# A change to a kernel

A Trainium2 kernel in Tile. Each change is traced through the code before it is run; then its result is given, and at the end why.

## The inputs

From the reference program:

~~~python
D_MODEL = 1024
BATCH = 1
SEQ = 1024
DEPTH = 2
HEAD_DIM = 64
A_HEADS = 4
A_QK_DIM = HEAD_DIM // 2
B_HEADS = 6
B_PATTERNS = ((128, 1), (512, 4), (2048, 16))
C_HEADS = 6
C_KV_HEADS = 2
C_HALF_WINDOW = 128
C_BLOCK = 128
Q_BLOCK = 128
N_ATTN_HEADS = A_HEADS + B_HEADS + C_HEADS
FFN_HIDDEN = -(-(8 * D_MODEL) // (3 * 256)) * 256
LN_EPS = 1e-5
NEG = -1e30
A_Q = A_HEADS * 2 * A_QK_DIM
A_K = A_HEADS * 2 * A_QK_DIM
A_V = A_HEADS * HEAD_DIM
B_Q = B_HEADS * HEAD_DIM
B_K = B_HEADS * HEAD_DIM
B_V = B_HEADS * HEAD_DIM
C_Q = C_HEADS * HEAD_DIM
C_K = C_KV_HEADS * HEAD_DIM
C_V = C_KV_HEADS * HEAD_DIM
IN_SPLITS = (A_Q, A_K, A_V, B_Q, B_K, B_V, C_Q, C_K, C_V)
IN_WIDTH = A_Q + A_K + A_V + B_Q + B_K + B_V + C_Q + C_K + C_V
VALUE_SLOTS = (2, 5, 8)
kernel_name = "hybrid_diff_dilated_swa_deepnorm_encoder"
_drawn_inputs = setup_inputs
def setup_inputs(seed: int = 0) -> dict:
    key = jax.random.key(seed)
    ks = jax.random.split(key, 13)
    beta = (8 * DEPTH) ** -0.25
    f32 = jnp.float32
    x = jax.random.normal(ks[0], (BATCH, SEQ, D_MODEL), f32)
    c = jax.random.normal(ks[1], (BATCH, D_MODEL), f32)
    w_ada = jax.random.normal(ks[2], (DEPTH, D_MODEL, 6 * D_MODEL), f32) * (0.1 * D_MODEL ** -0.5)
    b_ada = 0.02 * jax.random.normal(ks[3], (DEPTH, 6 * D_MODEL), f32)
    col_scale = np.ones((IN_WIDTH,), np.float32)
    off = 0
    for i, w in enumerate(IN_SPLITS):
        if i in VALUE_SLOTS:
            col_scale[off:off + w] = beta
        off += w
    w_in = jax.random.normal(ks[4], (DEPTH, D_MODEL, IN_WIDTH), f32) * (D_MODEL ** -0.5) * jnp.asarray(col_scale)
    lam = 0.1 * jax.random.normal(ks[5], (DEPTH, 4, A_QK_DIM), f32)
    subln_g = 1.0 + 0.02 * jax.random.normal(ks[6], (DEPTH, HEAD_DIM), f32)
    sink = 0.5 * jax.random.normal(ks[7], (DEPTH, C_HEADS), f32)
    w_out = jax.random.normal(ks[8], (DEPTH, D_MODEL, D_MODEL), f32) * (D_MODEL ** -0.5) * beta
    ln_g = 1.0 + 0.02 * jax.random.normal(ks[9], (DEPTH, 2, D_MODEL), f32)
    ln_b = 0.02 * jax.random.normal(ks[10], (DEPTH, 2, D_MODEL), f32)
    w_gu = jax.random.normal(ks[11], (DEPTH, D_MODEL, 2 * FFN_HIDDEN), f32) * (D_MODEL ** -0.5) * beta
    w_down = jax.random.normal(ks[12], (DEPTH, FFN_HIDDEN, D_MODEL), f32) * (FFN_HIDDEN ** -0.5) * beta
    return {"x": x, "c": c, "w_ada": w_ada, "b_ada": b_ada, "w_in": w_in, "lam": lam,
            "subln_g": subln_g, "sink": sink, "w_out": w_out, "ln_g": ln_g, "ln_b": ln_b,
            "w_gu": w_gu, "w_down": w_down}
def setup_inputs(seed=0):
    import zlib
    import numpy as np
    out = dict(_drawn_inputs(seed))
    spreads = {}
    factors = {'b_ada': 2.805, 'subln_g': 8.0, 'sink': 28.276}
    for name, (base, spread) in spreads.items():
        noise = np.random.default_rng([zlib.crc32(name.encode()), seed]).standard_normal(out[name].shape)
        drawn = base * np.exp(spread * noise) if base else spread * noise
        out[name] = __import__('jax').numpy.asarray(drawn.astype(out[name].dtype))
    for name, factor in factors.items():
        out[name] = (out[name] * factor).astype(out[name].dtype)
    return out
~~~

## The kernel

This version passes the check below. Parts that the changes do not touch are left out, as marked.

~~~python
import math
from contextlib import ExitStack
import numpy as np
import concourse.bass as bass
import concourse.tile as tile
from concourse import mybir
F32 = mybir.dt.float32
F32R = mybir.dt.float32r
F16 = mybir.dt.float16
I32 = mybir.dt.int32
AF = mybir.ActivationFunctionType
ALU = mybir.AluOpType
PSUM = bass.MemoryType.PSUM
DRAM = bass.MemoryType.DRAM
T = 1024
D = 1024
P = 128
NCH = 8
FH = 2816
NF = FH // P
DEPTH = 2
EPS = 1e-5
ALPHA = (2 * DEPTH) ** 0.25
BIG = 1e30
SLOPES = [float(np.float32(2.0 ** (-8.0 * i / 16))) for i in range(1, 17)]
SL_C = SLOPES[:6]
SL_A = SLOPES[6:10]
SL_B = SLOPES[10:]
C_ID, C_QS, C_BLK, C_D, C_DC = 0, 128, 136, 138, 138 + 1920
# ... lines 30 to 32 left out
C_ALL = C_I2 + 512
def const_table():
# ... lines 35 to 51 left out
    for jt in range(2):
        d = np.abs(p + 128 * jt - np.arange(256)[None])
        n = (d <= 64).astype(int) + (d % 4 == 0)
        t[:, C_D23 + 256 * jt:C_D23 + 256 * jt + 256] = np.where(n > 0, 4.0 * d, BIG)
        t[:, C_I2 + 256 * jt:C_I2 + 256 * jt + 256] = n == 2
    return t
class Trunk:
    def __init__(self, ctx, tc, x, c, w_ada, b_ada, w_in, lam, subln_g, sink, w_out, ln_g, ln_b, w_gu, w_down, ct, out):
# ... lines 60 to 63 left out
        pool = lambda n, **k: ctx.enter_context(tc.tile_pool(name=n, bufs=1, **k))
        self.cp = pool("const")
        self.sb = pool("work")
        self.reg = None
        self.ps = pool("ps", space=PSUM)
        self.dr = pool("scratch", space=DRAM)
        self.n = 0
        self.pending = []
    BUFS = dict(H=16, O=16, X=8, E=3, raw=3, wh=2, wl=2, ST=4, BE=8, CE=4, tab=1, V1=1, V2=1, bias=1, S=2, TA=2, MM=2)
    def t(self, tag, shape=(P, 1024), dt=F32):
        self.n += 1
        pool = self.ps if tag in ("S", "TA", "MM") else self.reg if tag in ("H", "BE", "CE", "tab", "V1", "V2", "bias") else self.sb
        return pool.tile(list(shape), dt, tag=tag, name=f"{tag}_{self.n}", bufs=self.BUFS[tag])
    def region(self):
        if self.reg is not None:
            self.reg.release()
        self.n += 1
        self.reg = self.tc.alloc_tile_pool(name=f"reg{self.n}", bufs=1, side="right", reuse_waits="tile")
    def small(self, shape, tag, bufs=2, dt=F32):
        self.n += 1
        return self.sb.tile(list(shape), dt, tag=tag, name=f"{tag}_{self.n}", bufs=bufs)
    def const(self, shape, name, dt=F32):
        return self.cp.tile(list(shape), dt, tag=name, name=name)
    def split(self, hi, lo, src):
        self.nc.scalar.copy(hi, src)
        self.nc.vector.tensor_tensor(out=lo, in0=src, in1=hi.bitcast(F32), op=ALU.subtract)
    def setup(self):
        nc = self.nc
# ... lines 92 to 103 left out
        ps = self.t("MM", (P, 512))
# ... lines 105 to 107 left out
        self.vec, self.der, self.lamneg, self.sinkb, self.subg = [], [], [], [], []
        for l in range(DEPTH):
# ... lines 110 to 124 left out
            g1 = self.const([P, 1], f"subgs{l}")
            nc.vector.tensor_scalar(out=g1, in0=g0, scalar1=1.0 - linit, scalar2=None, op0=ALU.mult)
            self.subg.append(g1)
            sk = self.const([P, 6], f"sink{l}")
            nc.sync.dma_start(sk, self.sink[l:l + 1, :].to_broadcast([P, 6]))
            self.sinkb.append(sk)
            lm = self.t("E", (P, 128))
            nc.sync.dma_start(lm, self.lam[l:l + 1].rearrange("o a b -> o (a b)").to_broadcast([P, 128]))
            lmv = lm.rearrange("p (a b c) -> p a b c", a=2, b=2)
            pr = self.t("E", (P, 2, 32))
            nc.vector.tensor_tensor(out=pr, in0=lmv[:, :, 0], in1=lmv[:, :, 1], op=ALU.mult)
            dot = self.small([P, 2], "lamd", 1)
            nc.vector.tensor_reduce(out=dot, in_=pr, axis=mybir.AxisListType.X, op=ALU.add)
            ex = self.small([P, 2], "lame", 1)
            nc.scalar.activation(ex, dot, AF.Exp)
            ln = self.const([P, 1], f"lamneg{l}")
            nc.vector.scalar_tensor_tensor(out=ln, in0=ex[:, 1:2], scalar=-linit, in1=ex[:, 0:1], op0=ALU.add, op1=ALU.subtract)
            self.lamneg.append(ln)
    def mod_block(self, l, b):
        nc = self.nc
        acc = self.t("ST", (P, 512))
        for k in range(NCH):
            raw = self.t("ST", (P, 512))
            nc.sync.dma_start(raw, self.w_ada[l, k * P:(k + 1) * P, b * 512:(b + 1) * 512])
            if k == 0:
                nc.vector.tensor_scalar(out=acc, in0=raw, scalar1=self.csil[:, 0:1], scalar2=None, op0=ALU.mult)
            else:
                nc.vector.scalar_tensor_tensor(out=acc, in0=raw, scalar=self.csil[:, k:k + 1], in1=acc, op0=ALU.mult, op1=ALU.add)
        self.pending.append((l, b, acc))
    def mod_finish(self):
        for a in self.pending:
            self.mod_columns(*a)
        self.pending = []
    def mod_columns(self, l, b, acc):
        nc = self.nc
        ps = self.t("MM", (P, 512))
        for j in range(4):
            nc.tensor.matmul(ps[:, j:j + 1], acc[:, j * P:(j + 1) * P], self.ones[:, 0:1], start=True, stop=True)
        d = self.der[l][:, b * 4:b * 4 + 4]
        v = self.vec[l][:, b * 4:b * 4 + 4]
        if b // 2 in (0, 3):
            nc.vector.tensor_tensor(out=d, in0=ps[:, :4], in1=v, op=ALU.add)
        else:
            nc.vector.scalar_tensor_tensor(out=d, in0=ps[:, :4], scalar=1.0, in1=v, op0=ALU.add, op1=ALU.add)
            if b // 2 in (2, 5):
                nc.vector.tensor_scalar(out=d, in0=d, scalar1=1.0 / ALPHA, scalar2=None, op0=ALU.mult)
    def load_w(self, src, kt):
        nc = self.nc
        wh, wl = self.t("wh", dt=F32R), self.t("wl", dt=F32R)
        for k in range(0, kt, 4):
            n = min(4, kt - k)
            raw = self.t("raw", (P, 512))
            nc.sync.dma_start(raw[:, :n * P].rearrange("p (k m) -> p k m", m=P), src[k * P:(k + n) * P].rearrange("(k p) m -> p k m", p=P))
            with self.tc.high_priority():
                self.split(wh[:, k * P:(k + n) * P], wl[:, k * P:(k + n) * P], raw[:, :n * P])
        return [a[:, :kt * P].rearrange("p (k m) -> p k m", m=P) for a in (wh, wl)]
    def proj(self, ps, w, a, half):
        nc = self.nc
        wh, wl = w
        sl = slice(half * 512, half * 512 + 512)
        n = len(a)
        for k, (ah, al) in enumerate(a):
            nc.tensor.matmul(ps, wh[:, k], ah[:, sl], start=k == 0, stop=False)
            nc.tensor.matmul(ps, wh[:, k], al[:, sl], start=False, stop=False)
            nc.tensor.matmul(ps, wl[:, k], ah[:, sl], start=False, stop=k == n - 1)
    def rsqrt(self, v, w):
        nc = self.nc
        y = self.small([P, w], "rsy", 2)
        nc.vector.tensor_scalar(out=y.bitcast(I32), in0=v.bitcast(I32), scalar1=-0.5, scalar2=1597463007.0, op0=ALU.mult, op1=ALU.add)
        for _ in range(3):
            a = self.small([P, w], "rsa", 2)
            nc.vector.tensor_tensor(out=a, in0=y, in1=y, op=ALU.mult)
            nc.vector.scalar_tensor_tensor(out=a, in0=a, scalar=-0.5, in1=v, op0=ALU.mult, op1=ALU.mult)
            z = self.small([P, w], "rsy", 2)
            nc.vector.scalar_tensor_tensor(out=z, in0=a, scalar=1.5, in1=y, op0=ALU.add, op1=ALU.mult)
            y = z
        return y
    def modulate(self, X, H, l, b, half):
        nc = self.nc
        sl = slice(half * 512, half * 512 + 512)
        d = self.der[l]
        for k in range(NCH):
            h = self.t("ST", (P, 512))
            nc.gpsimd.tensor_scalar(out=h, in0=X[k][:, sl], scalar1=d[:, (b + 1) * 8 + k:(b + 1) * 8 + k + 1],
                                    scalar2=d[:, b * 8 + k:b * 8 + k + 1], op0=ALU.mult, op1=ALU.add)
            self.split(H[k][0][:, sl], H[k][1][:, sl], h)
    def add_sum(self, acc, X, d, half):
        sl = slice(half * 512, half * 512 + 512)
        if d == 1:
            acc.append(self.t("ST", (P, 512)))
            self.nc.gpsimd.tensor_tensor(out=acc[0], in0=X[0][:, sl], in1=X[1][:, sl], op=ALU.add)
        elif d > 1:
            self.nc.gpsimd.tensor_tensor(out=acc[0], in0=acc[0], in1=X[d][:, sl], op=ALU.add)
    def layer_norm(self, X, l, i, half, acc):
        nc = self.nc
        sl = slice(half * 512, half * 512 + 512)
# ... lines 221 to 248 left out
    def group_a(self, l, H, outs):
# ... lines 250 to 258 left out
        keep = self.dr.tile([4, 2, P, T], F32, name=f"ka{self.n}", tag=f"ka{self.n}")
        VT = [[self.t("O", dt=F32R).rearrange("p (b h c) -> p b h c", b=4, h=2) for _ in range(2)] for _ in range(2)]
        for half in range(2):
# ... lines 262 to 289 left out
        for j in range(2):
            V = VT[j]
            stacks = []
            for m in range(4):
                Q, K = self.t("X", dt=F32R), self.t("X", dt=F32R)
# ... lines 295 to 300 left out
            for r in range(2):
                a = 2 * j + r
                m_a = SL_A[a]
                for g in range(4):
                    pt = [[self.t("O", dt=F32R).rearrange("p (k q) -> p k q", q=256) for _ in range(2)] for _ in range(2)]
                    for qi in range(2):
# ... lines 307 to 309 left out
                        for m in range(2):
                            Q, K = stacks[2 * r + m]
                            S = self.t("S")
# ... lines 313 to 325 left out
                        for kh in range(2):
# ... lines 327 to 330 left out
                            p3 = ps.rearrange("p (k q) -> p k q", q=P)
                            qs = slice(qi * P, qi * P + P)
                            self.split(pt[kh][0][:, :, qs], pt[kh][1][:, :, qs], p3)
                    av = self.t("TA", (P, 512))
                    n = 0
                    for kh in range(2):
                        for b in range(4):
                            for s in range(2):
                                nc.tensor.matmul(av[:, :256], V[kh][:, b, r, :], pt[kh][s][:, b, :], start=n == 0, stop=n == 15)
                                n += 1
                    own, oth = (slice(0, 64), slice(64, 128)) if r == 0 else (slice(64, 128), slice(0, 64))
                    tmp = self.small([P, 256], "fold", 1)
                    nc.scalar.copy(tmp[own], av[oth, :256])
                    nc.vector.tensor_tensor(out=raw[own, g * 256:g * 256 + 256], in0=av[own, :256], in1=tmp[own], op=ALU.add)
            oh, ol = self.t("O", dt=F32R), self.t("O", dt=F32R)
            outs.append((oh, ol))
            for half in range(2):
                sl = slice(half * 512, half * 512 + 512)
                sq = self.t("E", (P, 512))
                nc.scalar.activation(sq, raw[:, sl], AF.Square)
                ms = self.t("MM", (P, 512))
                for b in range(4):
                    nc.tensor.matmul(ms[:, 2 * b:2 * b + 2], sq[:, b * P:(b + 1) * P], self.blk, start=True, stop=True)
                le = self.small([P, 4, 2], "Ale")
                lv = L0[:, 2 * j:2 * j + 2, 4 * half:4 * half + 4].rearrange("p h b -> p b h")
                nc.vector.scalar_tensor_tensor(out=le, in0=lv, scalar=EPS, in1=lv, op0=ALU.mult, op1=ALU.mult)
                v = self.small([P, 8], "Av")
                nc.vector.tensor_tensor(out=v, in0=ms[:, :8], in1=le.rearrange("p b h -> p (b h)"), op=ALU.add)
                rr = self.rsqrt(v, 8)
                rb = self.t("TA", (P, 512))
                for b in range(4):
                    for r in range(2):
                        nc.tensor.matmul(rb[64 * r:64 * r + 64, b * P:(b + 1) * P], rr[:, 2 * b + r:2 * b + r + 1].to_broadcast([P, 64]), self.ident, start=True, stop=True)
                nc.vector.scalar_tensor_tensor(out=raw[:, sl], in0=raw[:, sl], scalar=self.subg[l], in1=rb, op0=ALU.mult, op1=ALU.mult)
                self.split(oh[:, sl], ol[:, sl], raw[:, sl])
    def project_bc(self, l, H, kqk, kv):
        nc = self.nc
        for j in (9, 12, 13, 0, 3, 6, 10, 1, 4, 7, 11, 2, 5, 8):
# ... lines 369 to 394 left out
    def fetch(self, src, tag="X"):
        t = self.t(tag)
        self.nc.sync.dma_start(t, src)
        return t
    def stack_q(self, src, r, tag):
        out = []
        for u in range(2):
            t = self.t(tag, dt=F32R)
            self.nc.sync.dma_start(t.bitcast(F32), src[u, 64 * r:64 * r + 64].rearrange("(o p) t -> o p t", o=1).to_broadcast([2, 64, T]))
            out.append(t)
        return out
    def stack_k(self, src, r, tag):
        t = self.t(tag, dt=F32R)
        self.nc.sync.dma_start(t.bitcast(F32), src[:, 64 * r:64 * r + 64])
        return t
    def scores(self, out, Q, K):
        self.nc.tensor.matmul(out, Q[0], K, start=True, stop=False)
        self.nc.tensor.matmul(out, Q[1], K, start=False, stop=True)
    def transpose_pv(self, av, e, blocks, r, flip):
        nc = self.nc
        ps = self.t("TA", (P, 512))
        pt = self.t("ST", (P, 512))
        for b, (v, c0, c1) in enumerate(blocks):
            nc.tensor.transpose(ps[:c1 - c0, b * P:b * P + P], e[:, c0:c1], self.ident)
        cp = nc.scalar.copy if flip else nc.vector.tensor_copy
        if all(c1 - c0 == P for _, c0, c1 in blocks):
            cp(pt[:, :len(blocks) * P], ps[:, :len(blocks) * P])
        else:
            for b, (v, c0, c1) in enumerate(blocks):
                cp(pt[:c1 - c0, b * P:b * P + P], ps[:c1 - c0, b * P:b * P + P])
        for b, (v, c0, c1) in enumerate(blocks):
            kk = slice(0, c1 - c0)
            nc.tensor.matmul(av, v[kk], pt[kk, b * P:b * P + P], start=b == 0, stop=b == len(blocks) - 1)
    def groups_bc(self, l, kqk, kv):
        nc = self.nc
        tab = self.t("tab", (P, 1664))
        nc.sync.dma_start(tab, self.ct[:, C_DC:C_DC + 1664])
        self.dc, self.d1, self.d23, self.i2 = tab[:, 0:384], tab[:, 384:640], tab[:, 640:1152], tab[:, 1152:1664]
        vc = self.fetch(kv[3].rearrange("(b p) f -> p b f", p=P)).rearrange("p (b f) -> p b f", f=P)
        kc = {}
        ob, oc = [], []
        for j in range(3):
            S = self.b_scores(l, j, kqk, kv)
            oc.append(self.c_pair(l, j, kqk, kc, vc))
            ob.append(self.b_values(l, j, *S))
        return ob + oc
    def c_pair(self, l, j, kqk, kc, vc):
        nc = self.nc
        oh, ol = self.t("O", dt=F32R), self.t("O", dt=F32R)
        av = [self.t("MM", (P, 512)) for _ in range(2)]
        for r in range(2):
            h = 2 * j + r
            m_h, kv = SL_C[h], h // 3
            if kv not in kc:
                kc[kv] = self.stack_k(kqk[9], kv, "X")
            Q = self.stack_q(kqk[6 + j], r, "E")
            mn, ls = self.small([P, 8], "Cmn"), self.small([P, 8], "Cls")
            sk, rc = self.small([P, 8], "Csk"), self.small([P, 8], "Crc")
            nsk = self.small([P, 1], "Cns")
            nc.vector.tensor_scalar(out=nsk, in0=self.sinkb[l][:, h:h + 1], scalar1=-1.0, scalar2=None, op0=ALU.mult)
            for i2 in range(4):
                S = self.t("S").rearrange("p (u k) -> p u k", u=2)
                e = self.t("CE", (P, 2, 384))
                for u in range(2):
                    i = i2 * 2 + u
                    k0, k1 = max(0, i - 1) * P, min(8, i + 2) * P
                    c0 = k0 - (i - 1) * P
                    cs = slice(c0, c0 + k1 - k0)
                    self.scores(S[:, u, cs], [q[:, i * P:(i + 1) * P] for q in Q], kc[kv][:, k0:k1])
                    nc.vector.tensor_tensor_reduce(out=e[:, u, cs], in0=S[:, u, cs], in1=self.dc[:, cs], op0=ALU.add, op1=ALU.min,
                                                   scale=m_h, scalar=nsk, accum_out=mn[:, i:i + 1])
                    nc.scalar.activation(e[:, u, cs], e[:, u, cs], AF.Exp, bias=mn[:, i:i + 1], scale=-1.0, accum_out=ls[:, i:i + 1])
                ii = slice(2 * i2, 2 * i2 + 2)
                nc.scalar.activation(sk[:, ii], mn[:, ii], AF.Exp, bias=self.sinkb[l][:, h:h + 1])
                nc.vector.tensor_tensor(out=sk[:, ii], in0=sk[:, ii], in1=ls[:, ii], op=ALU.add)
                nc.vector.reciprocal(rc[:, ii], sk[:, ii])
                for u in range(2):
                    i = i2 * 2 + u
                    bl = [b for b in range(3) if 0 <= i - 1 + b < 8]
                    cs = slice(bl[0] * P, bl[-1] * P + P)
                    nc.gpsimd.tensor_scalar(out=e[:, u, cs], in0=e[:, u, cs], scalar1=rc[:, i:i + 1], scalar2=1.0, op0=ALU.mult, op1=ALU.mult)
                    self.transpose_pv(av[i // 4][64 * r:64 * r + 64, (i % 4) * P:(i % 4 + 1) * P], e[:, u],
                                      [(vc[:, i - 1 + b, 64 * kv:64 * kv + 64], b * P, b * P + P) for b in bl], r, i % 2)
        for half in range(2):
            sl = slice(half * 512, half * 512 + 512)
            self.split(oh[:, sl], ol[:, sl], av[half])
        return oh, ol
    def b_scores(self, l, j, kqk, kv):
        nc = self.nc
        V1 = self.t("V1", (P, 9, P))
        nc.sync.dma_start(V1[0:64, 0], kv[j, 0:64])
        nc.sync.dma_start(V1[:, 1:8], kv[j, 64:960].rearrange("(b p) f -> p b f", p=P))
        nc.sync.dma_start(V1[0:64, 8], kv[j, 960:1024])
        V2 = self.t("V2", (P, 2, 4, P))
        for jt in range(2):
            nc.sync.dma_start(V2[:, jt], kv[j, 512 * jt:512 * jt + 512].rearrange("(p c) f -> p c f", c=4))
        own = [self.small([P, 2, 8, 2], f"Bst{s}") for s in range(2)]
        E1, E2 = [], []
        for r in range(2):
            m_h = SL_B[2 * j + r]
            Q = self.stack_q(kqk[j], r, "X")
            K = self.stack_k(kqk[3 + j], r, "X")
            qc = [q.rearrange("f (j p c) -> f c j p", j=2, c=4) for q in Q]
            kcl = K.rearrange("f (j c) -> f c j", c=4)
            bias = self.t("bias", (P, 512))
            nc.vector.scalar_tensor_tensor(out=bias, in0=self.i2, scalar=-math.log(2.0) / m_h, in1=self.d23, op0=ALU.mult, op1=ALU.add)
            e1, e2 = [], []
            for g in range(2):
                S = self.t("S").rearrange("p (u k) -> p u k", u=4)
                e = self.t("BE").rearrange("p (u k) -> p u k", u=4)
                e1.append(e)
                for u in range(4):
                    i = 4 * g + u
                    k0, k1 = max(0, i * P - 64), min(T, i * P + 192)
                    cs = slice(k0 - i * P + 64, k1 - i * P + 64)
                    self.scores(S[:, u, cs], [q[:, i * P:(i + 1) * P] for q in Q], K[:, k0:k1])
                    nc.vector.tensor_tensor_reduce(out=e[:, u, cs], in0=S[:, u, cs], in1=self.d1[:, cs], op0=ALU.add, op1=ALU.min,
                                                   scale=m_h, scalar=BIG, accum_out=own[0][:, r, i, 0:1])
                    nc.scalar.activation(e[:, u, cs], e[:, u, cs], AF.Exp, bias=own[0][:, r, i, 0:1], scale=-1.0, accum_out=own[0][:, r, i, 1:2])
            for jt in range(2):
                S = self.t("S").rearrange("p (u k) -> p u k", u=4)
                e = self.t("BE").rearrange("p (u k) -> p u k", u=4)
                e2.append(e)
                for c in range(4):
                    u = 4 * jt + c
                    self.scores(S[:, c], [q[:, c, jt] for q in qc], kcl[:, c])
                    nc.vector.tensor_tensor_reduce(out=e[:, c], in0=S[:, c], in1=bias[:, jt * 256:jt * 256 + 256], op0=ALU.add, op1=ALU.min,
                                                   scale=m_h, scalar=BIG, accum_out=own[1][:, r, u, 0:1])
                    nc.scalar.activation(e[:, c], e[:, c], AF.Exp, bias=own[1][:, r, u, 0:1], scale=-1.0, accum_out=own[1][:, r, u, 1:2])
            E1.append(e1)
            E2.append(e2)
        oth = [self.small([P, 2, 8, 2], f"Bso{s}") for s in range(2)]
        ex = self.dr.tile([2, 2, T, 2], F32, name=f"bx{l}{j}", tag=f"bx{l}{j}")
        for r in range(2):
            nat = lambda s: ex[s, r].rearrange("(i p) s -> p i s", p=P)
            cls = lambda s, jt: ex[s, r, 512 * jt:512 * jt + 512].rearrange("(p c) s -> p c s", c=4)
            nc.sync.dma_start(nat(0), own[0][:, r])
            for jt in range(2):
                nc.sync.dma_start(cls(1, jt), own[1][:, r, 4 * jt:4 * jt + 4])
            nc.sync.dma_start(oth[0][:, r], nat(1))
            for jt in range(2):
                nc.sync.dma_start(oth[1][:, r, 4 * jt:4 * jt + 4], cls(0, jt))
        return V1, V2, E1, E2, own, oth
    def b_values(self, l, j, V1, V2, E1, E2, own, oth):
        nc = self.nc
        oh, ol = self.t("O", dt=F32R), self.t("O", dt=F32R)
        fac = []
        for s in range(2):
            a, b = own[s], oth[s]
            M = self.small([P, 2, 8], "BM", 1)
            nc.vector.tensor_tensor(out=M, in0=a[:, :, :, 0], in1=b[:, :, :, 0], op=ALU.min)
            w = self.small([P, 2, 2, 8], "Bw", 1)
            nc.vector.tensor_tensor(out=w[:, 0], in0=M, in1=a[:, :, :, 0], op=ALU.subtract)
            nc.vector.tensor_tensor(out=w[:, 1], in0=M, in1=b[:, :, :, 0], op=ALU.subtract)
            nc.scalar.activation(w, w, AF.Exp)
            t1, t2 = self.small([P, 2, 8], "Bt1", 1), self.small([P, 2, 8], "Bt2", 1)
            nc.vector.tensor_tensor(out=t1, in0=w[:, 0], in1=a[:, :, :, 1], op=ALU.mult)
            nc.vector.tensor_tensor(out=t2, in0=w[:, 1], in1=b[:, :, :, 1], op=ALU.mult)
            nc.vector.tensor_tensor(out=t1, in0=t1, in1=t2, op=ALU.add)
            rc = self.small([P, 2, 8], "Brc", 1)
            nc.vector.reciprocal(rc, t1)
            f = self.small([P, 2, 8], f"Bf{s}")
            nc.vector.tensor_tensor(out=f, in0=rc, in1=w[:, 0], op=ALU.mult)
            fac.append(f)
        for half in range(2):
            sl = slice(half * 512, half * 512 + 512)
            o2 = self.t("E", (P, 512))
            for lay in (1, 0):
                av = self.t("MM", (P, 512))
                for q in range(4):
                    for r in range(2):
                        i = 4 * half + q
                        fr = slice(64 * r, 64 * r + 64)
                        e = (E2 if lay else E1)[r][half][:, q]
                        c0, c1 = (0, 256) if lay else (64 if i == 0 else 0, 192 if i == 7 else 256)
                        nc.gpsimd.tensor_scalar(out=e[:, c0:c1], in0=e[:, c0:c1], scalar1=fac[lay][:, r, i:i + 1], scalar2=1.0, op0=ALU.mult, op1=ALU.mult)
                        vs = [V2[:, 0, q, fr], V2[:, 1, q, fr]] if lay else [V1[:, i, fr], V1[:, i + 1, fr]]
                        self.transpose_pv(av[fr, q * P:(q + 1) * P], e, [(vs[0], c0, 128), (vs[1], 128, c1)], r, (q + r) % 2)
                if lay:
                    nc.scalar.copy(o2.rearrange("f (p c) -> f c p", c=4), av.rearrange("f (c p) -> f c p", c=4))
            nc.vector.tensor_tensor(out=o2, in0=av, in1=o2, op=ALU.add)
            self.split(oh[:, sl], ol[:, sl], o2)
        return oh, ol
    def residual(self, X, l, b, d, half, ps):
        sl = slice(half * 512, half * 512 + 512)
        self.nc.vector.scalar_tensor_tensor(out=X[d][:, sl], in0=ps, scalar=self.der[l][:, b * 8 + d:b * 8 + d + 1], in1=X[d][:, sl], op0=ALU.mult, op1=ALU.add)
    def new_h(self):
        return [(self.t("H", dt=F32R), self.t("H", dt=F32R)) for _ in range(NCH)]
    def gate(self, l, f, H, halves, sg, hid):
        nc = self.nc
        wg = self.load_w(self.w_gu[l][:, f * P:(f + 1) * P], NCH)
        for half in halves:
            ps = self.t("MM", (P, 512))
            self.proj(ps, wg, H, half)
            nc.scalar.activation(sg[:, half * 512:half * 512 + 512], ps, AF.Silu)
        wu = self.load_w(self.w_gu[l][:, FH + f * P:FH + (f + 1) * P], NCH)
        for half in halves:
            sl = slice(half * 512, half * 512 + 512)
            ps = self.t("TA", (P, 512))
            self.proj(ps, wu, H, half)
            nc.vector.tensor_tensor(out=sg[:, sl], in0=ps, in1=sg[:, sl], op=ALU.mult)
            self.split(hid[0][:, sl], hid[1][:, sl], sg[:, sl])
    def down(self, l, fs, hid, X, halves, acc=None):
        for d in range(NCH):
            wd = self.load_w(self.w_down[l][fs[0] * P:(fs[-1] + 1) * P, d * P:(d + 1) * P], len(fs))
            for half in halves:
                S = self.t("S", (P, 512))
                self.proj(S, wd, hid, half)
                self.residual(X, l, 5, d, half, S)
                if acc is not None:
                    self.add_sum(acc, X, d, half)
    GROUPS = ((0, 4), (4, 8), (8, 11), (11, 14), (14, 18), (18, 22))
# ... lines 607 to 632 left out
    def output(self, X, half):
        nc = self.nc
        for i in range(4 * half, 4 * half + 4):
            o = self.t("O")
            for kh in range(2):
                ps = self.t("TA", (P, 512))
                for b in range(4):
                    k = kh * 4 + b
                    nc.tensor.transpose(ps[:, b * P:(b + 1) * P], X[k][:, i * P:(i + 1) * P], self.ident)
                (nc.scalar.copy if kh else nc.vector.tensor_copy)(o[:, kh * 512:kh * 512 + 512], ps)
            nc.sync.dma_start(self.out[0, i * P:(i + 1) * P, :], o)
    def run(self):
        nc = self.nc
        self.setup()
        X = [self.t("X") for _ in range(NCH)]
# ... lines 648 to 662 left out
        H = self.new_h()
        for half in range(2):
            self.modulate(X, H, 0, 0, half)
        for l in range(DEPTH):
            xk = self.dr.tile([NCH, P, T], F32, name=f"xk{l}", tag=f"xk{l}")
            for k in range(NCH):
                nc.sync.dma_start(xk[k], X[k])
            O = []
            kqk = self.dr.tile([10, 2, P, T], F32, name=f"kqk{l}", tag=f"kqk{l}")
            kv = self.dr.tile([4, T, P], F32, name=f"kv{l}", tag=f"kv{l}")
            ga, gb = self.group_a(l, H, O), self.project_bc(l, H, kqk, kv)
            for u, _ in enumerate(ga):
                if u % 7 in (0, 2, 4):
                    next(gb, None)
            for _ in gb:
                pass
            self.region()
            if l == 0:
                for b in range(4, 12):
                    self.mod_block(0, b)
                    if b % 2:
                        self.mod_finish()
            O += self.groups_bc(l, kqk, kv)
            X = [self.fetch(xk[k], "X") for k in range(NCH)]
            self.region()
            H = self.new_h()
            for half in range(2):
                acc = []
                for d in range(NCH):
                    wt = self.load_w(self.w_out[l][:, d * P:(d + 1) * P], NCH)
                    ps = self.t("MM", (P, 512))
                    self.proj(ps, wt, O, half)
                    self.residual(X, l, 2, d, half, ps)
                    self.add_sum(acc, X, d, half)
                self.layer_norm(X, l, 0, half, acc)
                self.modulate(X, H, l, 3, half)
            last = l + 1 == DEPTH
            nxt = []
            def norm_half(half, acc):
                self.layer_norm(X, l, 1, half, acc)
                if last:
                    self.output(X, half)
                elif half:
                    self.modulate(X, nxt, l + 1, 0, half)
            def switch():
                if not last:
                    self.region()
                    nxt.extend(self.new_h())
                    self.modulate(X, nxt, l + 1, 0, 0)
            self.ffn(l, X, H, (norm_half, switch))
            H = nxt
        self.reg.release()
def trunk(tc, *args):
    with ExitStack() as ctx:
        Trunk(ctx, tc, *args).run()
_INS = ["x", "c", "w_ada", "b_ada", "w_in", "lam", "subln_g", "sink", "w_out", "ln_g", "ln_b", "w_gu", "w_down"]
def kernel(**inputs):
# ... lines 720 to 723 left out
    for name in _INS:
        a = np.ascontiguousarray(inputs[name])
        arrays[f"in_{name}"] = a
        args.append(nc.dram_tensor(f"in_{name}", a.shape, mybir.dt.from_np(a.dtype), kind="ExternalInput").ap())
    ct = const_table()
    arrays["in_ct"] = ct
    args.append(nc.dram_tensor("in_ct", ct.shape, F32, kind="ExternalInput").ap())
    args.append(nc.dram_tensor("out_0", (1, T, D), F32, kind="ExternalOutput").ap())
# ... lines 732 to 736 left out
~~~

## The check

Each version is built for the chip and then run in the instruction-level simulator with its race detector on. The run must end, and the outputs must be finite and agree with the reference within bounds. A version can fail by a data race, a semaphore race, a deadlock, NaN or inf, wrong values, a read of memory that it has not written, or a refusal by the build. The simulator fills memory that was never written with NaN and refuses most reads of bytes that still belong to an earlier tile. Tile gives a tile its slot at its first write; tiles of one tag take their slots in the order in which the code first writes them, while other ready work may be reordered; a deadlock over slots is found when the kernel is built.

## Change 1, to the kernel above

~~~diff
--- before.py
+++ after.py
@@ -69,10 +69,10 @@
         self.dr = pool("scratch", space=DRAM)
         self.n = 0
         self.pending = []
-    BUFS = dict(H=16, O=16, X=8, E=3, raw=3, wh=2, wl=2, ST=4, BE=8, CE=4, tab=1, V1=1, V2=1, bias=1, S=2, TA=2, MM=2)
+    BUFS = dict(H=16, O=16, X=8, E=3, raw=3, wh=2, wl=2, ST=4, BE=9, tab=1, V1=2, V2=2, bias=1, S=2, TA=2, MM=2)
     def t(self, tag, shape=(P, 1024), dt=F32):
         self.n += 1
-        pool = self.ps if tag in ("S", "TA", "MM") else self.reg if tag in ("H", "BE", "CE", "tab", "V1", "V2", "bias") else self.sb
+        pool = self.ps if tag in ("S", "TA", "MM") else self.reg if tag in ("H", "BE", "tab", "V1", "V2", "bias") else self.sb
         return pool.tile(list(shape), dt, tag=tag, name=f"{tag}_{self.n}", bufs=self.BUFS[tag])
     def region(self):
         if self.reg is not None:
@@ -140,11 +140,11 @@
             ln = self.const([P, 1], f"lamneg{l}")
             nc.vector.scalar_tensor_tensor(out=ln, in0=ex[:, 1:2], scalar=-linit, in1=ex[:, 0:1], op0=ALU.add, op1=ALU.subtract)
             self.lamneg.append(ln)
-    def mod_block(self, l, b):
-        nc = self.nc
-        acc = self.t("ST", (P, 512))
+    def mod_block(self, l, b, tag="ST"):
+        nc = self.nc
+        acc = self.t(tag, (P, 512))
         for k in range(NCH):
-            raw = self.t("ST", (P, 512))
+            raw = self.t(tag, (P, 512))
             nc.sync.dma_start(raw, self.w_ada[l, k * P:(k + 1) * P, b * 512:(b + 1) * 512])
             if k == 0:
                 nc.vector.tensor_scalar(out=acc, in0=raw, scalar1=self.csil[:, 0:1], scalar2=None, op0=ALU.mult)
@@ -348,7 +348,7 @@
                 sl = slice(half * 512, half * 512 + 512)
                 sq = self.t("E", (P, 512))
                 nc.scalar.activation(sq, raw[:, sl], AF.Square)
-                ms = self.t("MM", (P, 512))
+                ms = self.t("TA", (P, 512))
                 for b in range(4):
                     nc.tensor.matmul(ms[:, 2 * b:2 * b + 2], sq[:, b * P:(b + 1) * P], self.blk, start=True, stop=True)
                 le = self.small([P, 4, 2], "Ale")
@@ -431,30 +431,45 @@
         nc.sync.dma_start(tab, self.ct[:, C_DC:C_DC + 1664])
         self.dc, self.d1, self.d23, self.i2 = tab[:, 0:384], tab[:, 384:640], tab[:, 640:1152], tab[:, 1152:1664]
         vc = self.fetch(kv[3].rearrange("(b p) f -> p b f", p=P)).rearrange("p (b f) -> p b f", f=P)
-        kc = {}
-        ob, oc = [], []
-        for j in range(3):
-            S = self.b_scores(l, j, kqk, kv)
-            oc.append(self.c_pair(l, j, kqk, kc, vc))
-            ob.append(self.b_values(l, j, *S))
-        return ob + oc
-    def c_pair(self, l, j, kqk, kc, vc):
-        nc = self.nc
-        oh, ol = self.t("O", dt=F32R), self.t("O", dt=F32R)
-        av = [self.t("MM", (P, 512)) for _ in range(2)]
-        for r in range(2):
-            h = 2 * j + r
-            m_h, kv = SL_C[h], h // 3
-            if kv not in kc:
-                kc[kv] = self.stack_k(kqk[9], kv, "X")
-            Q = self.stack_q(kqk[6 + j], r, "E")
-            mn, ls = self.small([P, 8], "Cmn"), self.small([P, 8], "Cls")
-            sk, rc = self.small([P, 8], "Csk"), self.small([P, 8], "Crc")
-            nsk = self.small([P, 1], "Cns")
-            nc.vector.tensor_scalar(out=nsk, in0=self.sinkb[l][:, h:h + 1], scalar1=-1.0, scalar2=None, op0=ALU.mult)
-            for i2 in range(4):
+        kc, V = {}, {}
+        O = [(self.t("O", dt=F32R), self.t("O", dt=F32R)) for _ in range(6)]
+        S = {}
+        for h in range(9):
+            if h < 6:
+                if h % 2 == 0:
+                    V[h // 2] = self.b_load(kv[h // 2])
+                S[h] = self.b_scores(l, h, kqk)
+                if l == 0:
+                    self.mod_finish()
+                    self.mod_block(0, 4 + h, "raw")
+                    if h == 5:
+                        self.mod_finish()
+                        self.mod_block(0, 10, "raw")
+            if 1 <= h < 7:
+                self.c_head(l, h - 1, kqk, kc, vc, O[3 + (h - 1) // 2])
+            if 2 <= h < 8:
+                self.b_values(l, h - 2, V[(h - 2) // 2], O[(h - 2) // 2], *S[h - 2])
+        if l == 0:
+            self.mod_finish()
+            self.mod_block(0, 11, "raw")
+            self.mod_finish()
+        return O
+    def c_head(self, l, h, kqk, kc, vc, O):
+        nc = self.nc
+        j, r, kv, m_h = h // 2, h % 2, h // 3, SL_C[h]
+        fr = slice(64 * r, 64 * r + 64)
+        if kv not in kc:
+            kc[kv] = self.stack_k(kqk[9], kv, "X")
+        Q = self.stack_q(kqk[6 + j], r, "E")
+        mn, ls = self.small([P, 8], "Cmn"), self.small([P, 8], "Cls")
+        sk, rc = self.small([P, 8], "Csk"), self.small([P, 8], "Crc")
+        nsk = self.small([P, 1], "Cns")
+        nc.vector.tensor_scalar(out=nsk, in0=self.sinkb[l][:, h:h + 1], scalar1=-1.0, scalar2=None, op0=ALU.mult)
+        for half in range(2):
+            av = self.t("MM", (P, 512))
+            for i2 in (2 * half, 2 * half + 1):
                 S = self.t("S").rearrange("p (u k) -> p u k", u=2)
-                e = self.t("CE", (P, 2, 384))
+                e = self.t(("wh", "wl")[i2 % 2], (P, 2, 384))
                 for u in range(2):
                     i = i2 * 2 + u
                     k0, k1 = max(0, i - 1) * P, min(8, i + 2) * P
@@ -472,109 +487,104 @@
                     i = i2 * 2 + u
                     bl = [b for b in range(3) if 0 <= i - 1 + b < 8]
                     cs = slice(bl[0] * P, bl[-1] * P + P)
-                    nc.gpsimd.tensor_scalar(out=e[:, u, cs], in0=e[:, u, cs], scalar1=rc[:, i:i + 1], scalar2=1.0, op0=ALU.mult, op1=ALU.mult)
-                    self.transpose_pv(av[i // 4][64 * r:64 * r + 64, (i % 4) * P:(i % 4 + 1) * P], e[:, u],
+                    nc.vector.tensor_scalar(out=e[:, u, cs], in0=e[:, u, cs], scalar1=rc[:, i:i + 1], scalar2=None, op0=ALU.mult)
+                    self.transpose_pv(av[fr, (i % 4) * P:(i % 4 + 1) * P], e[:, u],
                                       [(vc[:, i - 1 + b, 64 * kv:64 * kv + 64], b * P, b * P + P) for b in bl], r, i % 2)
-        for half in range(2):
             sl = slice(half * 512, half * 512 + 512)
-            self.split(oh[:, sl], ol[:, sl], av[half])
-        return oh, ol
-    def b_scores(self, l, j, kqk, kv):
+            self.split(O[0][fr, sl], O[1][fr, sl], av[fr])
+    def b_load(self, kv):
         nc = self.nc
         V1 = self.t("V1", (P, 9, P))
-        nc.sync.dma_start(V1[0:64, 0], kv[j, 0:64])
-        nc.sync.dma_start(V1[:, 1:8], kv[j, 64:960].rearrange("(b p) f -> p b f", p=P))
-        nc.sync.dma_start(V1[0:64, 8], kv[j, 960:1024])
+        nc.sync.dma_start(V1[0:64, 0], kv[0:64])
+        nc.sync.dma_start(V1[:, 1:8], kv[64:960].rearrange("(b p) f -> p b f", p=P))
+        nc.sync.dma_start(V1[0:64, 8], kv[960:1024])
         V2 = self.t("V2", (P, 2, 4, P))
         for jt in range(2):
-            nc.sync.dma_start(V2[:, jt], kv[j, 512 * jt:512 * jt + 512].rearrange("(p c) f -> p c f", c=4))
-        own = [self.small([P, 2, 8, 2], f"Bst{s}") for s in range(2)]
+            nc.sync.dma_start(V2[:, jt], kv[512 * jt:512 * jt + 512].rearrange("(p c) f -> p c f", c=4))
+        return V1, V2
+    def b_scores(self, l, h, kqk):
+        nc = self.nc
+        j, r, m_h = h // 2, h % 2, SL_B[h]
+        own = [self.small([P, 8, 2], f"Bst{s}", 3) for s in range(2)]
+        Q = self.stack_q(kqk[j], r, "X")
+        K = self.stack_k(kqk[3 + j], r, "X")
+        qc = [q.rearrange("f (j p c) -> f c j p", j=2, c=4) for q in Q]
+        kcl = K.rearrange("f (j c) -> f c j", c=4)
+        bias = self.t("bias", (P, 512))
+        nc.vector.scalar_tensor_tensor(out=bias, in0=self.i2, scalar=-math.log(2.0) / m_h, in1=self.d23, op0=ALU.mult, op1=ALU.add)
         E1, E2 = [], []
-        for r in range(2):
-            m_h = SL_B[2 * j + r]
-            Q = self.stack_q(kqk[j], r, "X")
-            K = self.stack_k(kqk[3 + j], r, "X")
-            qc = [q.rearrange("f (j p c) -> f c j p", j=2, c=4) for q in Q]
-            kcl = K.rearrange("f (j c) -> f c j", c=4)
-            bias = self.t("bias", (P, 512))
-            nc.vector.scalar_tensor_tensor(out=bias, in0=self.i2, scalar=-math.log(2.0) / m_h, in1=self.d23, op0=ALU.mult, op1=ALU.add)
-            e1, e2 = [], []
-            for g in range(2):
-                S = self.t("S").rearrange("p (u k) -> p u k", u=4)
-                e = self.t("BE").rearrange("p (u k) -> p u k", u=4)
-                e1.append(e)
-                for u in range(4):
-                    i = 4 * g + u
-                    k0, k1 = max(0, i * P - 64), min(T, i * P + 192)
-                    cs = slice(k0 - i * P + 64, k1 - i * P + 64)
-                    self.scores(S[:, u, cs], [q[:, i * P:(i + 1) * P] for q in Q], K[:, k0:k1])
-                    nc.vector.tensor_tensor_reduce(out=e[:, u, cs], in0=S[:, u, cs], in1=self.d1[:, cs], op0=ALU.add, op1=ALU.min,
-                                                   scale=m_h, scalar=BIG, accum_out=own[0][:, r, i, 0:1])
-                    nc.scalar.activation(e[:, u, cs], e[:, u, cs], AF.Exp, bias=own[0][:, r, i, 0:1], scale=-1.0, accum_out=own[0][:, r, i, 1:2])
-            for jt in range(2):
-                S = self.t("S").rearrange("p (u k) -> p u k", u=4)
-                e = self.t("BE").rearrange("p (u k) -> p u k", u=4)
-                e2.append(e)
-                for c in range(4):
-                    u = 4 * jt + c
-                    self.scores(S[:, c], [q[:, c, jt] for q in qc], kcl[:, c])
-                    nc.vector.tensor_tensor_reduce(out=e[:, c], in0=S[:, c], in1=bias[:, jt * 256:jt * 256 + 256], op0=ALU.add, op1=ALU.min,
-                                                   scale=m_h, scalar=BIG, accum_out=own[1][:, r, u, 0:1])
-                    nc.scalar.activation(e[:, c], e[:, c], AF.Exp, bias=own[1][:, r, u, 0:1], scale=-1.0, accum_out=own[1][:, r, u, 1:2])
-            E1.append(e1)
-            E2.append(e2)
-        oth = [self.small([P, 2, 8, 2], f"Bso{s}") for s in range(2)]
-        ex = self.dr.tile([2, 2, T, 2], F32, name=f"bx{l}{j}", tag=f"bx{l}{j}")
-        for r in range(2):
-            nat = lambda s: ex[s, r].rearrange("(i p) s -> p i s", p=P)
-            cls = lambda s, jt: ex[s, r, 512 * jt:512 * jt + 512].rearrange("(p c) s -> p c s", c=4)
-            nc.sync.dma_start(nat(0), own[0][:, r])
-            for jt in range(2):
-                nc.sync.dma_start(cls(1, jt), own[1][:, r, 4 * jt:4 * jt + 4])
-            nc.sync.dma_start(oth[0][:, r], nat(1))
-            for jt in range(2):
-                nc.sync.dma_start(oth[1][:, r, 4 * jt:4 * jt + 4], cls(0, jt))
-        return V1, V2, E1, E2, own, oth
-    def b_values(self, l, j, V1, V2, E1, E2, own, oth):
-        nc = self.nc
-        oh, ol = self.t("O", dt=F32R), self.t("O", dt=F32R)
+        for g in range(2):
+            S = self.t("S").rearrange("p (u k) -> p u k", u=4)
+            e = self.t("BE").rearrange("p (u k) -> p u k", u=4)
+            E1.append(e)
+            for u in range(4):
+                i = 4 * g + u
+                k0, k1 = max(0, i * P - 64), min(T, i * P + 192)
+                cs = slice(k0 - i * P + 64, k1 - i * P + 64)
+                self.scores(S[:, u, cs], [q[:, i * P:(i + 1) * P] for q in Q], K[:, k0:k1])
+                nc.vector.tensor_tensor_reduce(out=e[:, u, cs], in0=S[:, u, cs], in1=self.d1[:, cs], op0=ALU.add, op1=ALU.min,
+                                               scale=m_h, scalar=BIG, accum_out=own[0][:, i, 0:1])
+                nc.scalar.activation(e[:, u, cs], e[:, u, cs], AF.Exp, bias=own[0][:, i, 0:1], scale=-1.0, accum_out=own[0][:, i, 1:2])
+        for jt in range(2):
+            S = self.t("S").rearrange("p (u k) -> p u k", u=4)
+            e = self.t("BE").rearrange("p (u k) -> p u k", u=4)
+            E2.append(e)
+            for c in range(4):
+                u = 4 * jt + c
+                self.scores(S[:, c], [q[:, c, jt] for q in qc], kcl[:, c])
+                nc.vector.tensor_tensor_reduce(out=e[:, c], in0=S[:, c], in1=bias[:, jt * 256:jt * 256 + 256], op0=ALU.add, op1=ALU.min,
+                                               scale=m_h, scalar=BIG, accum_out=own[1][:, u, 0:1])
+                nc.scalar.activation(e[:, c], e[:, c], AF.Exp, bias=own[1][:, u, 0:1], scale=-1.0, accum_out=own[1][:, u, 1:2])
+        oth = [self.small([P, 8, 2], f"Bso{s}", 3) for s in range(2)]
+        ex = self.dr.tile([2, T, 2], F32, name=f"bx{l}{h}", tag=f"bx{l}{h}")
+        nat = lambda s: ex[s].rearrange("(i p) s -> p i s", p=P)
+        cls = lambda s, jt: ex[s, 512 * jt:512 * jt + 512].rearrange("(p c) s -> p c s", c=4)
+        nc.sync.dma_start(nat(0), own[0])
+        for jt in range(2):
+            nc.sync.dma_start(cls(1, jt), own[1][:, 4 * jt:4 * jt + 4])
+        nc.sync.dma_start(oth[0], nat(1))
+        for jt in range(2):
+            nc.sync.dma_start(oth[1][:, 4 * jt:4 * jt + 4], cls(0, jt))
+        return E1, E2, own, oth
+    def b_values(self, l, h, V, O, E1, E2, own, oth):
+        nc = self.nc
+        V1, V2 = V
+        r = h % 2
+        fr = slice(64 * r, 64 * r + 64)
         fac = []
         for s in range(2):
             a, b = own[s], oth[s]
-            M = self.small([P, 2, 8], "BM", 1)
-            nc.vector.tensor_tensor(out=M, in0=a[:, :, :, 0], in1=b[:, :, :, 0], op=ALU.min)
-            w = self.small([P, 2, 2, 8], "Bw", 1)
-            nc.vector.tensor_tensor(out=w[:, 0], in0=M, in1=a[:, :, :, 0], op=ALU.subtract)
-            nc.vector.tensor_tensor(out=w[:, 1], in0=M, in1=b[:, :, :, 0], op=ALU.subtract)
+            M = self.small([P, 8], "BM", 1)
+            nc.vector.tensor_tensor(out=M, in0=a[:, :, 0], in1=b[:, :, 0], op=ALU.min)
+            w = self.small([P, 2, 8], "Bw", 1)
+            nc.vector.tensor_tensor(out=w[:, 0], in0=M, in1=a[:, :, 0], op=ALU.subtract)
+            nc.vector.tensor_tensor(out=w[:, 1], in0=M, in1=b[:, :, 0], op=ALU.subtract)
             nc.scalar.activation(w, w, AF.Exp)
-            t1, t2 = self.small([P, 2, 8], "Bt1", 1), self.small([P, 2, 8], "Bt2", 1)
-            nc.vector.tensor_tensor(out=t1, in0=w[:, 0], in1=a[:, :, :, 1], op=ALU.mult)
-            nc.vector.tensor_tensor(out=t2, in0=w[:, 1], in1=b[:, :, :, 1], op=ALU.mult)
+            t1, t2 = self.small([P, 8], "Bt1", 1), self.small([P, 8], "Bt2", 1)
+            nc.vector.tensor_tensor(out=t1, in0=w[:, 0], in1=a[:, :, 1], op=ALU.mult)
+            nc.vector.tensor_tensor(out=t2, in0=w[:, 1], in1=b[:, :, 1], op=ALU.mult)
             nc.vector.tensor_tensor(out=t1, in0=t1, in1=t2, op=ALU.add)
-            rc = self.small([P, 2, 8], "Brc", 1)
+            rc = self.small([P, 8], "Brc", 1)
             nc.vector.reciprocal(rc, t1)
-            f = self.small([P, 2, 8], f"Bf{s}")
+            f = self.small([P, 8], f"Bf{s}")
             nc.vector.tensor_tensor(out=f, in0=rc, in1=w[:, 0], op=ALU.mult)
             fac.append(f)
         for half in range(2):
             sl = slice(half * 512, half * 512 + 512)
-            o2 = self.t("E", (P, 512))
+            o2 = self.t("ST", (P, 512))
             for lay in (1, 0):
                 av = self.t("MM", (P, 512))
                 for q in range(4):
-                    for r in range(2):
-                        i = 4 * half + q
-                        fr = slice(64 * r, 64 * r + 64)
-                        e = (E2 if lay else E1)[r][half][:, q]
-                        c0, c1 = (0, 256) if lay else (64 if i == 0 else 0, 192 if i == 7 else 256)
-                        nc.gpsimd.tensor_scalar(out=e[:, c0:c1], in0=e[:, c0:c1], scalar1=fac[lay][:, r, i:i + 1], scalar2=1.0, op0=ALU.mult, op1=ALU.mult)
-                        vs = [V2[:, 0, q, fr], V2[:, 1, q, fr]] if lay else [V1[:, i, fr], V1[:, i + 1, fr]]
-                        self.transpose_pv(av[fr, q * P:(q + 1) * P], e, [(vs[0], c0, 128), (vs[1], 128, c1)], r, (q + r) % 2)
+                    i = 4 * half + q
+                    e = (E2 if lay else E1)[half][:, q]
+                    c0, c1 = (0, 256) if lay else (64 if i == 0 else 0, 192 if i == 7 else 256)
+                    nc.gpsimd.tensor_scalar(out=e[:, c0:c1], in0=e[:, c0:c1], scalar1=fac[lay][:, i:i + 1], scalar2=1.0, op0=ALU.mult, op1=ALU.mult)
+                    vs = [V2[:, 0, q, fr], V2[:, 1, q, fr]] if lay else [V1[:, i, fr], V1[:, i + 1, fr]]
+                    self.transpose_pv(av[fr, q * P:(q + 1) * P], e, [(vs[0], c0, 128), (vs[1], 128, c1)], r, q % 2)
                 if lay:
-                    nc.scalar.copy(o2.rearrange("f (p c) -> f c p", c=4), av.rearrange("f (c p) -> f c p", c=4))
-            nc.vector.tensor_tensor(out=o2, in0=av, in1=o2, op=ALU.add)
-            self.split(oh[:, sl], ol[:, sl], o2)
-        return oh, ol
+                    nc.scalar.copy(o2[fr].rearrange("f (p c) -> f c p", c=4), av[fr].rearrange("f (c p) -> f c p", c=4))
+            nc.vector.tensor_tensor(out=o2[fr], in0=av[fr], in1=o2[fr], op=ALU.add)
+            self.split(O[0][fr, sl], O[1][fr, sl], o2[fr])
     def residual(self, X, l, b, d, half, ps):
         sl = slice(half * 512, half * 512 + 512)
         self.nc.vector.scalar_tensor_tensor(out=X[d][:, sl], in0=ps, scalar=self.der[l][:, b * 8 + d:b * 8 + d + 1], in1=X[d][:, sl], op0=ALU.mult, op1=ALU.add)
@@ -677,11 +687,6 @@
             for _ in gb:
                 pass
             self.region()
-            if l == 0:
-                for b in range(4, 12):
-                    self.mod_block(0, b)
-                    if b % 2:
-                        self.mod_finish()
             O += self.groups_bc(l, kqk, kv)
             X = [self.fetch(xk[k], "X") for k in range(NCH)]
             self.region()
~~~

### Trace

1. The diff, in order.
 - `BUFS`: BE 8 to 9, V1 1 to 2, V2 1 to 2; CE is removed.
 - `t`: CE leaves the region list.
 - `mod_block`: takes a tag; acc and raw come from it.
 - `group_a`: `ms` moves from MM to TA.
 - `groups_bc`: 12 O handles are created up front. The loop over `h in range(9)` runs `b_scores(h)`, `c_head(h-1)`, `b_values(h-2)`, with adaLN blocks 4 to 11 interleaved on tag raw.
 - `c_head`: one head; `e` uses wh/wl; one MM tile per half; the scaling moves to Vector; the split covers 64 partitions.
 - `b_load`: V1 and V2 once per pair.
 - `b_scores`: one head, four BE tiles, stats Bst/Bso with 3 slots, DRAM `bx{l}{h}`.
 - `b_values`: one head; `o2` on ST; writes on `fr`.
 - `run`: the old adaLN loop is removed.

2. Space. V1 adds 9*128*4 = 4608 bytes per partition, V2 adds 4096 and BE adds 4096; CE frees 4*768*4 = 12288. The region grows by 512 bytes. Bst and Bso each go from two slots of 128 bytes to three of 64, per s. The full total cannot be formed because some lines are left out; growth is small.

3. adaLN blocks. h=0..5 issue blocks 4..9, h=5 adds block 10, and the tail adds 11. A `mod_finish` stands between successive blocks, so at most one acc is pending, leaving two of the three raw slots for loads. Each tile is 512 wide. All of `der[0]` from block 4 on is written before `residual(X, l, 2, ...)` in code order. This closes.

4. `ms` on TA. Are two TA slots enough? `ms` is last read by the add into `v`, and `rb` is written after `rsqrt(v)`, so both need not be live. Interleaved `project_bc` is partly left out; nothing printed holds a TA tile across this. No fault is shown.

5. Tag X: `vc` and one of `kc[0]` and `kc[1]` at a time stay live, and each score head takes three (Q, Q, K). That is 2+3 = 5 of 8 slots, and a head's three are released when its own scores end. Tag E: two Q tiles per C head, 3 slots; the earlier pair is released by its own matmuls. Both close.

6. Tag O: `group_a` leaves 4 tiles and `groups_bc` has 12, giving 16 of 16. Each is first written at rows 0 to 63 by the even head, then rows 64 to 127 by the odd one. Every row is covered for heads 0 to 5 in both families. Closed.

7. Operands. `split(O[0][fr, sl], O[1][fr, sl], av[fr])` has one PSUM input and one SBUF input on Vector, on the same partitions. The GpSimd scaling in `b_values` touches `e` in SBUF only. The new Vector scaling reads SBUF `e` and `rc`. In `o2[fr]` only the written rows are read. These are legal.

8. `wh`/`wl` for `e`: a 768-element tile in a 1024-element slot. `i2 % 2` alternates the tags, two slots each. Each `e` is finished within its own `i2` step, so no slot is held further.

9. V1 and V2: at h=2 `V[1]` is loaded while `V[0]` is still needed by `b_values(0)` and `b_values(1)`; two slots suffice. At h=4 `V[2]` needs `V[0]` released, and `b_values(1)` at h=3 precedes it. Bst and Bso: at h=2 heads 0, 1 and 2 are live, three slots. Closed.

10. BE. `b_scores` does `e = self.t("BE")` twice for `g` and twice for `jt`, four per head, all returned for `b_values`. By hand:
 - h=0: head 0 takes four, total 4.
 - h=1: head 1 takes four, total 8. `c_head(0)` uses none.
 - h=2: `b_scores(2)` needs four more, total 12, while `b_values(0)`, the last reader of head 0's four, stands after it in the code.
 The limit is 9. Head 2's g=0 tile takes the ninth slot; its g=1 tile must wait for a release by `b_values(0)`.

11. Can `b_values(0)` be scheduled ahead, since other ready work may be reordered? Its inputs are ready: E tiles, V, own, oth. Its GpSimd scaling and first steps could go. But its `av = self.t("MM", ...)` is first written by `transpose_pv`, and MM tiles are first written in code order. Before it in that order stand both `av` tiles of `c_head(1)`, called earlier in the same trip. TA and ST tiles have the same order.

12. Can `c_head(1)` be done first, then? Its `av` depends on `e`, which is filled from `S = self.t("S")`. The S tag has two slots, and S tiles of `b_scores(2)` precede it: g=0, g=1, jt=0, jt=1.
 - S(g=0) is read into BE slot nine and released.
 - S(g=1) takes its slot at its first matmul, but its reader `tensor_tensor_reduce(out=e[:, u, cs], in0=S[:, u, cs] ...)` writes the tile without a slot, so S(g=1) stays held.
 - S(jt=0) takes the other slot; its BE tile also waits.
 - S(jt=1) finds no slot, so `c_head(1)`'s first S tile is never written.

13. The cycle: BE(head 2, g=1) waits for `b_values(0)`; that waits for MM/TA tiles behind `c_head(1)`; that waits for an S slot behind S(jt=1); that waits for S(g=1) to be read; its reader waits for BE(head 2, g=1). Could any head 0 BE tile be released partway? E2[0] is last read by the transposes of half 0, lay 1, already inside `b_values(0)` and needing a TA tile. No release comes earlier, so the ninth slot does not break the cycle.

14. In the old order `b_scores(j)` made eight BE tiles, `c_pair` none, and `b_values(j)` freed them before `b_scores(j+1)`; eight slots were exact. The new order keeps three heads alive, as the three Bst slots confirm, which needs a ninth through twelfth tile before any release.

15. Weighing: the other places close on the printed lines. The BE shortage arises at h=2 of layer 0 on every schedule that keeps the per-tag order, and comes before any value is computed. The forecast is a deadlock over slots, found at build.

Verdict before the run: it deadlocks (chance of passing: 5 in 100).

### Result

The version deadlocked.

~~~text
DeadlockException: Deadlock detected!
Tile bias_1001_4535 (needed by I-4536, InstTensorScalarPtr from kernel.py::514) is waiting for a slot of tag 'bias' of pool 'reg783' (bufs=1); all of that tag's slots are held by bias_892_4094.
Tile Cns_1140_5106 (needed by I-5107, InstTensorScalarPtr from kernel.py::467) is waiting for a slot of tag 'Cns' of pool 'work' (bufs=2); all of that tag's slots are held by Cns_1028_4657, Cns_919_4217.
Tile BE_896_4115 (needed by I-4118, InstCustomDveAnt from kernel.py::525) is waiting for a slot of tag 'BE' of pool 'reg783' (bufs=9); all of that tag's slots are held by BE_807_3705, BE_809_3723, BE_811_3741, BE_813_3759, BE_832_3821, BE_834_3839, BE_836_3857, BE_838_3875, BE_894_4097.
Tile S_899_4150 (needed by I-4152, InstMatmult from kernel.py::411) is waiting for a slot of tag 'S' of pool 'ps' (bufs=2); all of that tag's slots are held by S_895_4114, S_897_4132.
Tile E_1023_4651 (needed by I-4652, InstDMACopy from kernel.py::403) is waiting for a slot of tag 'E' of pool 'work' (bufs=3); all of that tag's slots are held by E_1022_4649, E_913_4209, E_914_4211.
Tile V1_1105_4967 (needed by I-4968, InstDMACopy from kernel.py::498) is waiting for a slot of tag 'V1' of pool 'reg783' (bufs=2); all of that tag's slots are held by V1_798_3687, V1_885_4079.
Tile V2_1106_4971 (needed by I-4972, InstDMACopy from kernel.py::503) is waiting for a slot of tag 'V2' of pool 'reg783' (bufs=2); all of that tag's slots are held by V2_799_3691, V2_886_4083.
Tile X_1109_4976 (needed by I-4977, InstDMACopy from kernel.py::403) is waiting for a slot of tag 'X' of pool 'work' (bufs=8); all of that tag's slots are held by X_1000_4533, X_785_3673, X_851_3933, X_889_4088, X_890_4090, X_891_4092, X_998_4529, X_999_4531.
Tile raw_1124_5071 (needed by I-5074, InstTensorScalarPtr from kernel.py::150) is waiting for a slot of tag 'raw' of pool 'work' (bufs=3); all of that tag's slots are held by raw_1013_4624, raw_1125_5072, raw_904_4184.
[cut]
~~~

## Trying a fix

Steps 10 to 13 found this fault. BE_896 is head 2's g=1 tile, shut out by nine held BE tiles; S_899 is its jt=1 score tile, behind S_895 and S_897. The repair puts b_values(h-2) before b_scores(h); twelve BE slots would cost 12288 bytes.

~~~diff
--- before.py
+++ after.py
@@ -436,4 +436,6 @@
         S = {}
         for h in range(9):
+            if 2 <= h < 8:
+                self.b_values(l, h - 2, V[(h - 2) // 2], O[(h - 2) // 2], *S[h - 2])
             if h < 6:
                 if h % 2 == 0:
@@ -448,6 +450,4 @@
             if 1 <= h < 7:
                 self.c_head(l, h - 1, kqk, kc, vc, O[3 + (h - 1) // 2])
-            if 2 <= h < 8:
-                self.b_values(l, h - 2, V[(h - 2) // 2], O[(h - 2) // 2], *S[h - 2])
         if l == 0:
             self.mod_finish()
~~~

At most heads h-1 and h now hold BE tiles, eight of nine, and every release a new tile needs stands earlier in the code. V1, V2, Bst, X, O and MM also fit. The region needs 62976 bytes per partition, below the 65536 of tag H. The remaining risk is a second fault in a left-out line or in the partition-sliced writes, hidden so far by the failed build; it looks small. Chance of passing: 88 in 100.

The patched version passed the check.

The pass confirms that the build finds no slot deadlock and that the outputs agree in the simulator; the patched version was not run on a chip. The patch cures the fault for the check. It gives up `b_scores(h)` standing ahead of `b_values(h-2)`. "At most heads h-1 and h now hold BE tiles" holds in code order only: the ninth slot lets head h's first BE tile be written before head h-2 releases.

## Why change 1 failed

The rule comes from the check's text: a tile takes its slot at its first write, and tiles of one tag take slots in code order. A consumer that frees slots must therefore not stand, through any shared tag, behind a tile that the producer waiting for them cannot write before it gets them. Before the change, `b_values(l, j, *S)` ended each trip, so all eight BE tiles had their last reader ahead of the next `b_scores`.

On a chip. The build stops while the instructions are being ordered, so no program exists and nothing reaches a chip.

The trace in hindsight. The cause was found, and steps 10 to 13 decided it. Step 3's "leaving two of the three raw slots for loads" holds in code order but not as a bound on the stuck state: by the tile count, raw_904 and raw_1013 are the accumulators of h=2 and h=3, both held together with raw_1125, so one slot served loads. The patched version keeps the same raw code and passed. Step 4 leaned on partly left-out `project_bc` lines; the build of the patched version, where a deadlock over slots would show, bears it out, as it does the O, X, V1 and V2 counts.

To carry over. When a software pipeline is reordered so that a producer runs ahead of the consumer that frees its tiles, count the live tiles of each tag up to the last tile that the producer writes before the consumer, then follow the shared tags to see whether the consumer can run early.
